# A change to a kernel

A Trainium2 kernel in raw Bass. Each change is traced through the code before it is run; then its result is given, and at the end why.

## The inputs

From the reference program:

~~~python
D_MODEL = 1024
BATCH = 1
SEQ = 256
DEPTH = 1
CHUNK = 64
EPS = 1e-6
LRU_WIDTH = D_MODEL
LRU_HEADS = 8
LRU_HEAD_DIM = LRU_WIDTH // LRU_HEADS
LRU_CONV = 4
LRU_C = 8.0
CONV_WIDTH = D_MODEL
CONV_GROUPS = 8
CONV_K = 3
N_BRANCHES = 2
IN_COLS = 2 * LRU_WIDTH + 3 * CONV_WIDTH + N_BRANCHES * D_MODEL
PEER_HEADS = 8
PEER_NKEYS = 128
PEER_N = PEER_NKEYS * PEER_NKEYS
PEER_DKEY = 256
PEER_HALF = PEER_DKEY // 2
PEER_TOPK = 16
PEER_BLOCK = 128
DEPTH_2 = 2
N_MIXERS = 4
ROPE_THETA = 500000.0
Q_BLOCK = 128
LN_EPS = 1e-5
RMS_EPS = 1e-6
MAX_POS_OFFSET = 4096
DIFF_HEADS = 8
DIFF_HEAD_DIM = 64
FOX_HEADS = 16
FOX_HEAD_DIM = 64
MLA_HEADS = 16
MLA_NOPE = 64
MLA_ROPE = 32
MLA_V = 64
MLA_Q_RANK = 384
MLA_KV_RANK = 256
MOBA_HEADS = 16
MOBA_HEAD_DIM = 64
MOBA_BLOCK = 256
MOBA_TOPK = 3
MOBA_Q_CHUNK = 32
PARTIAL_ROT = 64 // 4
D_FF = 2816
CONV_WIDTH_2 = 3
DEEPNORM_ALPHA = (2 * DEPTH_2) ** 0.25
DEEPNORM_BETA = (8 * DEPTH_2) ** -0.25
_drawn_inputs = setup_inputs
def setup_inputs(seed=0):
    out = dict(first_inputs(seed))
    for name, value in second_inputs(seed + 1).items():
        if name != "x":
            out[name + "_2"] = value
    return out
def setup_inputs(seed=0):
    import zlib
    import numpy as np
    out = dict(_drawn_inputs(seed))
    spreads = {}
    factors = {'b_a': 37.703,
     'b_x': 25.341,
     'diff_lambda_q2_2': 8.0,
     'diff_lambda_k2_2': 8.0,
     'diff_subln_g_2': 86.277,
     'ffn_conv_b_2': 8.0,
     'diff_lambda_q1_2': 64.0,
     'diff_lambda_k1_2': 8.0}
    for name, (base, spread) in spreads.items():
        noise = np.random.default_rng([zlib.crc32(name.encode()), seed]).standard_normal(out[name].shape)
        drawn = base * np.exp(spread * noise) if base else spread * noise
        out[name] = __import__('jax').numpy.asarray(drawn.astype(out[name].dtype))
    for name, factor in factors.items():
        out[name] = (out[name] * factor).astype(out[name].dtype)
    return out
~~~

## The kernel

This version passes the check below. Parts that the changes do not touch are left out, as marked.

~~~python
import math
from contextlib import ExitStack
import numpy as np
import concourse.bass as bass
from concourse import mybir
F32 = mybir.dt.float32
F32R = mybir.dt.float32r
I32 = mybir.dt.int32
U32 = mybir.dt.uint32
ALU = mybir.AluOpType
ACT = mybir.ActivationFunctionType
AX = mybir.AxisListType
SEQ, D = 256, 1024
PARTS = 128
TB = SEQ // PARTS
KC = D // PARTS
HALF = 512
# ... lines 18 to 20 left out
D_FF = 2816
FF_CHUNKS = D_FF // PARTS
# ... lines 23 to 31 left out
IDENT, PERM, IOTA, FREQ, HSEL = 0, 128, 256, 384, 385
# ... lines 33 to 46 left out
        self.it, self.per = None, 0
    def enter(self, it, per, rounds_before=0):
        self.it, self.per = it, per
# ... lines 50 to 53 left out
        self.base, self.n, self.it = self.start + rounds * self.per, 0, None
# ... lines 55 to 63 left out
    def link(self, ins):
        self.step(ins)
        self.wait()
# ... lines 67 to 70 left out
RING = 4
def start_of(phase):
    count = 0
# ... lines 74 to 78 left out
class Piece:
    def __init__(self, phase, k, it=0, per=0):
        assert per % RING == 0 or isinstance(it, int)
        self.n = (start_of(phase) if phase else 0) + k
        self.it, self.per = it, per
        if isinstance(it, int):
            self.n, self.it, self.per = self.n + it * per, 0, 0
    @property
    def slot(self):
        return self.n % RING
    @property
    def before(self):
        return self.n // RING if isinstance(self.it, int) else self.it * (self.per // RING) + self.n // RING
    @property
    def count(self):
        return self.n // RING + 1 if isinstance(self.it, int) else self.it * (self.per // RING) + (self.n // RING + 1)
    @property
    def held(self):
        return HELD.get(self.n) if isinstance(self.it, int) else None
    @property
    def passed_by(self):
        return sum(1 for n in HELD if n < self.n and n % RING == self.slot)
    @property
    def free(self):
        return self.before - self.passed_by
    @property
    def done(self):
        return self.count - self.passed_by
    @property
    def loads(self):
        return 16 * self.count if isinstance(self.it, int) else self.it * (16 * self.per // RING) + 16 * (self.n // RING + 1)
    def later(self, k):
        p = Piece(None, 0)
        p.n, p.it, p.per = self.n + k, self.it, self.per
        return p
# ... lines 114 to 119 left out
def piece_u(j, it=0):
    return Piece("expert", j if j < 3 else 2 * j - 2, it, 8)
def piece_v(j, it=0):
    return Piece("expert", 2 * j + 3, it, 8) if j < LATE - 3 else Piece("expert", j + LATE, it, 4)
def piece_gate(l, n, it=0):
    return Piece(f"ffn{l}", 3 * n - 1 if n else 0, it, 12)
def piece_up(l, n, it=0):
    return Piece(f"ffn{l}", 3 * n if n else 1, it, 12)
def piece_out(l, n, it=0):
# ... lines 129 to 137 left out
def build(nc, x, w_mix, w_gate, w_out, w_query, keys, u_tab, v_tab, diff_qk, diff_v, diff_out,
# ... lines 139 to 141 left out
    with ctx:
# ... lines 143 to 147 left out
        high = sb("high", [PARTS, RING * D], F32R)
        low = sb("low", [PARTS, RING * D], F32R)
        h_tok = sb("h_tok", [PARTS, TB * D])
        x_parts = sb("x_parts", [PARTS, 2 * KC * SEQ], F32R)
        xh, xl = x_parts[:, 0:KC * SEQ], x_parts[:, KC * SEQ:]
# ... lines 153 to 170 left out
        with ExitStack() as over_arena:
# ... lines 172 to 174 left out
            late_high, late_low = (over(f"late_{part}", HOLD * D) for part in ("high", "low"))
# ... lines 176 to 178 left out
            held_high, held_low = (over(f"held_{part}", HOLD * D) for part in ("high", "low"))
        with ExitStack() as over_arena:
            def over(name, n, dt=F32R):
                return over_arena.enter_context(nc.sbuf_tensor(name, [PARTS, n], dt))
            over("below_merged", 4096, F32)
            merged_h, merged_l = (over(f"merged_{part}", KC * SEQ) for part in ("h", "l"))
        arena = sb("arena", [PARTS, ARENA])
# ... lines 186 to 198 stand in the diff
        def cols(t, p, lo=0, n=D):
            return t[:, p.slot * D + lo:p.slot * D + lo + n]
        def w_high(p, lo=0, n=D):
            if p.held is None:
                return cols(high, p, lo, n)
            where, i = p.held
            return {"late": late_high, "held": held_high}[where][:, i * D + lo:i * D + lo + n]
        def w_low(p, lo=0, n=D):
            if p.held is None:
                return cols(low, p, lo, n)
            where, i = p.held
            return {"late": late_low, "held": held_low}[where][:, i * D + lo:i * D + lo + n]
        def y_parts(n, count):
            if n < count - HOLD:
                return chunk_of(yh, n % 2), chunk_of(yl, n % 2)
            i = n - (count - HOLD)
# ... lines 215 to 219 left out
        def chunk_of(t, k):
            return t[:, k * SEQ:(k + 1) * SEQ]
# ... lines 222 to 231 left out
        def turned_part(t, n):
            return t[:, :].rearrange("p (c t) -> p c t", c=KC)[:, 4 * (n % 2):4 * (n % 2) + 4, n // 2 * PARTS:(n // 2 + 1) * PARTS]
        ident = consts[:, IDENT:IDENT + PARTS]
# ... lines 235 to 246 left out
        tmp = part(18944, TB * D)
# ... lines 248 to 267 left out
        qs = part(0, 4 * SEQ)
# ... lines 269 to 281 left out
        xf = part(13312, KC * SEQ)
# ... lines 283 to 301 left out
        gate_sum = [part(1600 + 256 * n, 256) for n in range(2)]
        up_sum = [part(2112 + 256 * n, 256) for n in range(2)]
        fbias = spare[:, 2 * FF_CHUNKS * 4:2 * FF_CHUNKS * 4 + 32]
        gate, gate_e, log_gate, gate_t2, gate_t3 = (part(14592 + 64 * n, 64) for n in range(5))
# ... lines 306 to 320 left out
        slot_loaded, slot_high, slot_low, slot_done = (
            [sem(f"slot_{what}{s}") for s in range(RING)] for what in ("loaded", "high", "low", "done"))
# ... lines 323 to 328 left out
        turned_high, xc_high, merged_high, coef_high = (
            sem(n) for n in ("turned_high", "xc_high", "merged_high", "coef_high"))
# ... lines 331 to 335 left out
        normed, turned, xT_ready = sem("normed"), sem("turned"), sem("xT_ready")
# ... lines 337 to 342 left out
        q_summed = sem("q_summed")
        q_ready, score_done, sc_ready, sc_used = (sem(n) for n in ("q_ready", "score_done", "sc_ready", "sc_used"))
# ... lines 345 to 352 left out
        xf_ready, early_done, early_gelu, early_weighed = (
            sem(n) for n in ("xf_ready", "early_done", "early_gelu", "early_weighed"))
# ... lines 355 to 367 left out
        ffn_sems = [{n: sem(f"ffn{l}_{n}") for n in ("gate_half", "up_half", "conv_ready", "silu_ready", "hid_ready", "hid_high", "hid_low")} for l in range(2)]
# ... lines 369 to 373 left out
        def opening(it):
            return isinstance(it, int) and it == 0
# ... lines 376 to 426 left out
        def _(sp):
            def load(p, src, n=D):
                if not (isinstance(p.before, int) and p.before == 0):
                    sp.wait_ge(slot_low[p.slot], p.before)
                sp.dma_start(cols(raw, p, 0, n), src).then_inc(slot_loaded[p.slot], 16)
# ... lines 432 to 440 left out
            for b in range(TB):
                sp.dma_start(h_tok[:, b * D:b * D + HALF], x[:, b, 0:HALF]).then_inc(x_loaded[b], 16)
# ... lines 443 to 448 left out
            for it, early in enumerate(EARLY_OF_ROUND):
# ... lines 450 to 461 left out
                if it == 0:
                    sp.wait_ge(h_ready, TB)
                    sp.dma_start(h_saved, h_tok[:, :]).then_inc(h_kept, 16)
# ... lines 465 to 490 left out
            def attention_weights(kind, v_src, qk_src, out_src):
                if kind == "fox":
# ... lines 493 to 495 left out
                    sp.wait_ge(slot_low[p.slot], p.before)
                    sp.dma_start(by_head[:, :, 0:16], from_head[:, :, 0:16]).then_inc(forget_loaded, 16)
                    sp.dma_start(by_head[:, :, 16:], from_head[:, :, 0:PARTS - 16]).then_inc(slot_loaded[p.slot], 16)
# ... lines 499 to 536 left out
            for n in range(2 * TB):
                sp.wait_ge(normed, 6 * 2 * TB + n + 1)
                sp.dma_start(out[:, n // 2, n % 2 * HALF:(n % 2 + 1) * HALF], h_tok[:, n * HALF:(n + 1) * HALF]).then_inc(stored, 16)
            sp.wait_ge(stored, 16 * 2 * TB)
        @block.gpsimd
        def _(pool):
# ... lines 543 to 553 left out
            pool.wait_ge(slot_high[second.slot], 1)
            pool.tensor_tensor(cols(low, second), cols(raw, second), cols(high, second).bitcast(F32), ALU.subtract).then_inc(slot_low[second.slot], 1)
# ... lines 556 to 573 left out
        def _(a):
            chain = Chain(a, act_steps)
            for b in range(TB):
                a.dma_start(h_tok[:, b * D + HALF:(b + 1) * D], x[:, b, HALF:D]).then_inc(x_loaded[b], 16)
# ... lines 578 to 591 left out
            def norm(k, k_turn, next_pieces, centred=True, gain=None):
# ... lines 593 to 595 left out
                evacuate_turned(k_turn, (0, 1), gain)
                sum_squares(k, 1, centred)
                evacuate_turned(k_turn, (2, 3), gain)
            def take_high(p, n=D):
                a.wait_ge(slot_loaded[p.slot], p.loads)
                if isinstance(p.before, int) and p.n == start_of("fox_f"):
                    a.wait_ge(forget_loaded, 16)
                if p.held is None and not (isinstance(p.before, int) and p.before == 0):
                    a.wait_ge(slot_done[p.slot], p.free)
                a.activation(w_high(p, 0, n), cols(raw, p, 0, n), ACT.Copy).then_inc(slot_high[p.slot], 1)
            def ahead(p, n=D):
                if p.n + RING < TOTAL:
                    take_high(p.later(RING), n)
            def evacuate_turned(k, quarters, gain=None):
# ... lines 610 to 620 stand in the diff
            a.activation(stats[:, 46:47], stats[:, 47:48], ACT.Square)
            for b in range(TB):
                sum_squares(0, b, False)
            take_high(Piece("mix", 0))
            a.wait_ge(params_loaded, 16)
            for n in range(4):
# ... lines 627 to 629 left out
                for c in (2 * n, 2 * n + 1):
                    ins = a.activation(chunk_of(xh, c), bank(4 + n, c % 2 * SEQ, SEQ), ACT.Copy, scale=params[:, c * NP + G1:c * NP + G1 + 1])
# ... lines 632 to 639 left out
            def merged_high_part(c):
                a.wait_ge(merged_ready, c + 1)
                a.activation(at(merged_h, c * SEQ, SEQ), at(arena, M_OUT + c * SEQ, SEQ), ACT.Copy).then_inc(merged_high, 1)
            def mix_round(c, last=False):
                later = not opening(c)
                piece = [Piece("mix", g, c, 8) for g in range(8)]
# ... lines 646 to 650 left out
                a.activation(vb_sb, bank(1, 0, SEQ), ACT.Copy).then_inc(vb_ready, 1)
                a.wait_ge(xc_ready, c + 1)
                if later:
                    a.wait_ge(slot_done[3], piece[7].later(-8).count)
                a.activation(chunk_of(yh, 0), xc, ACT.Copy).then_inc(xc_high, 1)
# ... lines 656 to 689 left out
            norm(1, 1, [Piece("query", 2), Piece("query", 3)], False, G2)
            early = 0
            for it in range(4):
                for q in range(4):
                    p = Piece("query", 4 * it + q)
# ... lines 695 to 701 stand in the diff
                if it >= 2:
                    a.wait_ge(sc_used, it - 1)
                for b in range(TB):
                    ins = a.activation(sc[it % 2][:, b * HALF:(b + 1) * HALF], bank(2 * (it % 2) + b), ACT.Copy)
                ins.then_inc(sc_ready, 1)
                for early in range(early, early + EARLY_OF_ROUND[it]):
                    a.wait_ge(early_done, early + 1)
                    a.activation(part((FIRST_NATIVE + early) * SEQ, SEQ), bank(4 + early % 4, 0, SEQ), ACT.Gelu_apprx_tanh
                                 ).then_inc(early_gelu, 1)
                early += 1
            a.wait_ge(shifted_ready, 1)
            a.activation(sel[:, 0:SEQ], sel[:, 0:SEQ], ACT.Exp).then_inc(exp_ready, 1)
            def lead_gelu(k):
                p = piece_staged(k)
                a.wait_ge(slot_done[p.slot], p.done)
# ... lines 717 to 722 left out
            a.activation(yh[:, 0:SEQ], bank(0, SEQ, SEQ), ACT.Copy).then_inc(chosen_ready, 1)
            a.activation(weight, bank(0, 0, SEQ), ACT.Copy).then_inc(chosen_ready, 1)
# ... lines 725 to 727 left out
            a.activation(yh[:, SEQ:], bank(1, 0, SEQ), ACT.Copy).then_inc(chosen_ready, 1)
# ... lines 729 to 745 left out
            for n in range(GROUPS):
# ... lines 747 to 750 left out
                a.activation(weights_of(n, 0, j_end), scattered(n)[:, :, 0:j_end], ACT.Copy).then_inc(w_written, 1)
                if n + 2 < GROUPS:
                    act_hots(n + 2)
                if n % 2 == 1:
# ... lines 755 to 758 left out
                    a.wait_ge(slot_done[p.slot], p.done)
# ... lines 760 to 769 left out
            def coef_high_part(j, it=0, first=False):
                if j < LATE:
                    a.wait_ge(coef_ready, it * 4 + (j + 1))
                if not first and j < NKEYS - HOLD:
                    p = piece_v(j - 2, it)
                    a.wait_ge(slot_done[p.slot], p.done)
                a.activation(y_parts(j, NKEYS)[0], coefficients(j, it), ACT.Copy).then_inc(coef_high, 1)
# ... lines 777 to 799 left out
            def turned_group_high(k, g):
                a.wait_ge(turned, 4 * k + g + 1)
                a.activation(xh[:, g * HALF:(g + 1) * HALF], bank(GROUP_BANKS[g]), ACT.Copy, scale=subln_column).then_inc(turned_high, 1)
            def attention(kind, s, k_turn):
                if kind == "diff":
# ... lines 805 to 810 left out
                    a.activation(ident_r, ident, ACT.Copy).then_inc(mask_high, 1)
                if kind == "fox":
# ... lines 813 to 816 left out
                    a.activation(ones_r, ones[0:32, :], ACT.Copy).then_inc(ones_high, 1)
                for k in range(2 if kind == "diff" else 1, KC):
                    ahead(Piece(f"{kind}_v", k))
                    if kind == "fox" and k == 3:
                        a.wait_ge(c16_ready, 1)
                        a.activation(c_rounded, c16, ACT.Copy).then_inc(c_high, 1)
# ... lines 823 to 828 left out
                def qk_out(it, e):
                    k_piece = Piece(f"{kind}_qk", 2 * e + 1, it, 4)
                    a.wait_ge(slot_done[k_piece.slot], k_piece.done)
                    if not opening(it):
                        a.wait_ge(s["rope_done" if kind == "diff" else "scores_done"], it * 2 + (e - 1))
                    a.activation(qk[e], bank(qk_bank(kind, it, e)), ACT.Copy).then_inc(s["qk_ready"], 1)
                def exponentials(it, e):
                    a.wait_ge(s["max_ready"], it * 2 + (e + 1))
                    for m in range(4):
                        n = keys_of(m % 2)
                        src = bank(2 * e + m // 2, m % 2 * SEQ, n) if kind == "diff" else sm[:, m * SEQ:m * SEQ + n]
# ... lines 840 to 890 left out
                def pair_of_fox(it, e, last=False):
# ... lines 892 to 903 left out
                    a.activation(chunk_of(oh, n1 - 1), bank(7, 0, SEQ), ACT.Copy).then_inc(s["o_high"], 1)
# ... lines 905 to 921 left out
                        ahead(Piece("fox_qk", n))
                    exponentials(0, 0)
                    all_pairs(a, pair_of_fox, unrolled=True)
            def ffn(l):
                s = ffn_sems[l]
# ... lines 927 to 938 stand in the diff
                        p = piece_out(l, n - 2, it)
                        a.wait_ge(slot_done[p.slot], p.done)
                    a.activation(y_parts(n, FF_CHUNKS)[0], hid[n % 2], ACT.Copy).then_inc(s["hid_high"], 1)
                def step(n, it):
                    if n + 1 < FF_CHUNKS:
                        hidden(n + 1, it, first=(opening(it) and n == 0))
# ... lines 945 to 948 left out
            norm(3, 4, [piece_up(0, 1).later(-1), piece_up(0, 1)])
            load_rows(3, 2)
            ffn(0)
            norm(4, 5, [piece_value("fox", 2)])
            load_rows(5, 2)
            attention("fox", att_sems[1], 6)
            norm(5, 6, [piece_up(1, 1).later(-1), piece_up(1, 1)])
            load_rows(7, 2)
            ffn(1)
            for b in range(TB):
# ... lines 959 to 970 stand in the diff
                    pe.matmul(bank(b, 3 * PARTS, PARTS), ident, ident, start=True, stop=True)
            def products(dst, left, right, start, stop):
                pe.matmul(dst, left[1], right[0], start=start, stop=False)
                pe.matmul(dst, left[0], right[1], start=False, stop=False)
                return pe.matmul(dst, left[0], right[0], start=False, stop=stop)
            def project_in(p, dst, opens=False):
                pe.wait_ge(slot_low[p.slot], p.count)
                for k in range(KC):
                    if opens and k % 2 == 0:
                        pe.wait_ge(xT_ready, k // 2 + 1)
                    ins = products(dst, (cols(high, p, k * PARTS, PARTS), cols(low, p, k * PARTS, PARTS)),
                                   (chunk_of(xh, k), chunk_of(xl, k)), k == 0, k == KC - 1)
                ins.then_inc(slot_done[p.slot], 1)
            both = x_parts[:, :].rearrange("p (h k t) -> p h k t", h=2, k=KC)
            def project_in_halves(p, b):
                pe.wait_ge(slot_low[p.slot], p.count)
                for k in range(KC):
                    pe.matmul(bank(b).rearrange("p (h t) -> p h t", h=2), cols(high, p, k * PARTS, PARTS), both[:, :, k, :],
# ... lines 989 to 1005 stand in the diff
                if last:
                    for half in range(2):
                        cs, dst = (half * HALF, HALF), bank(2 * t + half)
                        pe.matmul(dst, src_low[:, xs], w_high(p, *cs), start=False, stop=False)
                        pe.matmul(dst, src_high[:, xs], w_low(p, *cs), start=False, stop=False)
                        pe.matmul(dst, src_high[:, xs], w_high(p, *cs), start=False, stop=True).then_inc(tile_done[t], 1)
                    return
                for half in range(2):
                    pe.matmul(bank(2 * t + half), src_low[:, xs], w_high(p, half * HALF, HALF), start=first, stop=False)
                for half in range(2):
                    pe.matmul(bank(2 * t + half), src_high[:, xs], w_low(p, half * HALF, HALF), start=False, stop=False)
                for half in range(2):
                    ins = pe.matmul(bank(2 * t + half), src_high[:, xs], w_high(p, half * HALF, HALF), start=False, stop=stop)
                return ins
            def project_out(p, src_high, src_low, k, first, stop=False):
                for t in range(TB):
                    ins = project_tile(p, t, src_high, src_low, k, first, False, stop)
                ins.then_inc(slot_done[p.slot], 1)
# ... lines 1024 to 1035 left out
            def mix_round(c):
# ... lines 1037 to 1044 left out
                gate = Piece("mix", 7, c, 8)
                pe.wait_ge(xc_low, c + 1)
                pe.wait_ge(slot_low[gate.slot], gate.count)
                if later:
                    pe.wait_ge(ri_ready, c)
                for n in range(2):
                    ins = products(bank(5, n * SEQ, SEQ), (cols(high, gate, n * PARTS, PARTS), cols(low, gate, n * PARTS, PARTS)),
                                   (chunk_of(yh, 0), chunk_of(yl, 0)), True, True)
                ins.then_inc(slot_done[gate.slot], 1)
# ... lines 1054 to 1058 left out
                project_out(Piece("mix_out", k), merged_h, merged_l, k, k == 0)
            for t in range(TB):
                for k in range(KC - HOLD, KC):
                    if t == 1 and k == KC - 1:
                        turn(tmp, 1, (0, 1))
# ... lines 1064 to 1088 stand in the diff
                                        keysT[:, (4 * it + q) * PARTS:(4 * it + q + 1) * PARTS], start=True, stop=True)
                ins.then_inc(score_done, 1)
                if it == 0:
                    pe.wait_ge(xf_ready, 1)
                for early in range(early, early + EARLY_OF_ROUND[it]):
                    pe.wait_ge(early_loaded[early % 4], 16 * (early // 4 + 1))
                    if early >= 4:
                        pe.wait_ge(early_gelu, early - 3)
                    for k in range(KC):
                        ins = pe.matmul(bank(4 + early % 4, 0, SEQ), early_u[early % 4][:, k * PARTS:(k + 1) * PARTS],
                                        chunk_of(xf, k), start=(k == 0), stop=(k == KC - 1))
                    ins.then_inc(early_done, 1)
                early += 1
            pe.wait_ge(early_gelu, NATIVE)
# ... lines 1103 to 1149 left out
            def values_of_diff():
                p = [Piece("diff_v", k) for k in range(KC)]
                pe.wait_ge(xT_ready, 4 * 2 + 1)
# ... lines 1153 to 1157 left out
                pe.wait_ge(xT_ready, 4 * 2 + 3)
                for k in range(4):
                    project_tile(p[k], 1, xh, xl, k, k == 0, False).then_inc(slot_done[p[k].slot], 1)
                pe.wait_ge(xT_ready, 4 * 2 + 4)
                for k in range(4, KC):
                    project_out(p[k], xh, xl, k, False, k == KC - 1)
            def forget_tile(t):
                p = Piece("fox_f", 0)
                pe.wait_ge(slot_low[p.slot], p.count)
# ... lines 1167 to 1171 left out
            def values_of_fox():
# ... lines 1173 to 1175 left out
                pe.wait_ge(xT_ready, 4 * 5 + 1)
# ... lines 1177 to 1181 left out
                pe.wait_ge(xT_ready, 4 * 5 + 2)
                forget_tile(0)
                turn(h_tok, 4, (3,))
                pe.wait_ge(xT_ready, 4 * 5 + 3)
                for k in range(3):
                    if k == 2:
                        pe.wait_ge(xT_ready, 4 * 5 + 4)
                        forget_tile(1).then_inc(slot_done[Piece("fox_f", 0).slot], 1)
                    project_tile(p[k], 1, xh, xl, k, k == 0, False).then_inc(slot_done[p[k].slot], 1)
# ... lines 1191 to 1198 left out
            def attention(kind, s, k_turn):
# ... lines 1200 to 1216 left out
                def scores(it, e, opened=False):
                    src = (qkr if kind == "diff" else qk)[e]
# ... lines 1219 to 1231 left out
                def turn_group(g):
# ... lines 1233 to 1235 left out
                    else:
                        pe.wait_ge(xT_ready, 4 * k_turn + g - 1)
# ... lines 1238 to 1243 left out
                def output(k, t):
# ... lines 1245 to 1249 left out
                    else:
                        pe.wait_ge(xT_ready, 4 * k_turn + k // 2 + 1)
# ... lines 1252 to 1254 left out
                    if t == 1 and p.held is None:
                        ins.then_inc(slot_done[p.slot], 1)
# ... lines 1257 to 1350 left out
                project(0, 1, 0)
                project(0, 1, 1)
                scores(0, 0)
                all_pairs(pe, pair, unrolled=(kind == "fox"))
            def ffn(l, k_turn):
# ... lines 1356 to 1373 stand in the diff
                        project_out(piece_out(l, n, it), *y_parts(n, FF_CHUNKS), 0, first=(opening(it) and n == 0))
                    elif n > FF_CHUNKS - HOLD:
                        held_out(n - 1, 0)
                def held_out(n, t):
                    pe.wait_ge(s["hid_low"], n + 1)
                    project_tile(piece_out(l, n), t, *y_parts(n, FF_CHUNKS), 0, first=False, last=(n == FF_CHUNKS - 1))
                ffn_steps(pe, step)
                held_out(FF_CHUNKS - 1, 0)
                for n in range(FF_CHUNKS - HOLD, FF_CHUNKS):
# ... lines 1383 to 1388 left out
        def _(v):
            chain = Chain(v, dve_steps)
            link = chain.link
            def take_low(p, n=D):
                v.wait_ge(slot_high[p.slot], p.count)
                v.tensor_tensor(w_low(p, 0, n), cols(raw, p, 0, n), w_high(p, 0, n).bitcast(F32), ALU.subtract
                                ).then_inc(slot_low[p.slot], 1)
            def ahead(p, n=D):
                if p.n + RING < TOTAL:
                    take_low(p.later(RING), n)
            def low_of(dst, src, src_high):
                return v.tensor_tensor(dst, src, src_high.bitcast(F32), ALU.subtract)
            def evacuate_turned(k, quarters, gain=None):
# ... lines 1402 to 1412 stand in the diff
            def log1p_of_exp(dst, e, t):
                z, z2 = t
                link(v.tensor_scalar(z, e, 2.0, None, ALU.add))
                link(v.reciprocal(z, z))
                link(v.tensor_tensor(z, z, e, ALU.mult))
                link(v.tensor_tensor(z2, z, z, ALU.mult))
                link(v.tensor_scalar(dst, z2, 1.0 / 15.0, None, ALU.mult))
                for n in (13, 11, 9, 7, 5, 3):
                    link(v.scalar_tensor_tensor(out=dst, in0=dst, scalar=1.0 / n, in1=z2, op0=ALU.add, op1=ALU.mult))
                link(v.scalar_tensor_tensor(out=dst, in0=dst, scalar=1.0, in1=z, op0=ALU.add, op1=ALU.mult))
                link(v.tensor_scalar(dst, dst, 2.0, None, ALU.mult))
# ... lines 1424 to 1428 left out
            def scale(k, b, quarters=None):
                v.wait_ge(rstd_ready, TB * k + b + 1)
                for n in quarters or (2 * b, 2 * b + 1):
                    hs = slice(n * HALF, (n + 1) * HALF)
                    v.tensor_scalar(tmp[:, hs], h_tok[:, hs], rstd[:, b:b + 1], None, ALU.mult).then_inc(normed, 1)
# ... lines 1434 to 1484 left out
            for n in range(4):
# ... lines 1486 to 1489 left out
                ins.then_inc(xT_ready, 1)
# ... lines 1491 to 1512 left out
            def merged_low_part(c):
                v.wait_ge(merged_high, c + 1)
                low_of(at(merged_l, c * SEQ, SEQ), at(arena, M_OUT + c * SEQ, SEQ), at(merged_h, c * SEQ, SEQ)).then_inc(merged_low, 1)
            def mix_round(c, last=False):
# ... lines 1517 to 1521 left out
                piece = [Piece("mix", g, c, 8) for g in range(8)]
                v.wait_ge(slot_done[0], piece[0].count)
# ... lines 1524 to 1536 left out
                low_of(chunk_of(yl, 0), xc, chunk_of(yh, 0)).then_inc(xc_low, 1)
# ... lines 1538 to 1547 left out
                v.wait_ge(slot_done[3], piece[3].count)
# ... lines 1549 to 1580 left out
            v.tensor_reduce(lam2, pairs, AX.X, ALU.add).then_inc(lamdot_ready, 1)
# ... lines 1582 to 1599 left out
            def add_mixed(b):
                for n in (2 * b, 2 * b + 1):
                    v.wait_ge(tile_done[b], n % 2 + 1)
                    h = h_tok[:, n * HALF:(n + 1) * HALF]
# ... lines 1604 to 1608 left out
            add_mixed(1)
            evacuate_turned(1, (0,), G2)
            variance(1, 1, EPS_RMS)
            evacuate_turned(1, (1,), G2)
            scale(1, 1)
# ... lines 1614 to 1626 stand in the diff
                v.wait_ge(sc_ready, it + 1)
                for q in range(4 * it, 4 * it + 4):
                    ahead(Piece("query", q))
                tiles = [(b, q) for b in range(TB) for q in range(4)]
                def scores(b, q):
# ... lines 1632 to 1742 left out
            def sum_halves(j, it=0, first=False):
                p = piece_u(j, it)
                v.wait_ge(slot_done[p.slot], p.done)
                if not first:
                    v.wait_ge(gelu_ready, it * 4 + (j - 1))
                v.tensor_reduce(u_sum[j % 2], halves(4 + j % 4), AX.X, ALU.add).then_inc(u_summed, 1)
# ... lines 1749 to 1751 left out
            def coef_low_part(j, it=0):
                v.wait_ge(coef_high, it * 4 + (j + 1))
                y_high, y_low = y_parts(j, NKEYS)
                low_of(y_low, coefficients(j, it), y_high).then_inc(coef_low, 1)
# ... lines 1756 to 1819 left out
            def attention(kind, s, k_turn):
                v_done = 0
                if kind == "fox":
                    v.wait_ge(mask_loaded, 16)
                    ahead(Piece("fox_v", 0))
                    v.wait_ge(slot_done[Piece("fox_f", 0).slot], Piece("fox_f", 0).done)
# ... lines 1826 to 1828 left out
                    v.scalar_tensor_tensor(out=gate_e, in0=gate, scalar=-1.0, in1=gate, op0=ALU.mult, op1=ALU.max).then_inc(fz_ready, 1)
# ... lines 1830 to 1833 left out
                    v.tensor_tensor(gate, gate, log_gate, ALU.subtract).then_inc(gate_ready, 1)
# ... lines 1835 to 1856 left out
                def turned_group_low(g):
                    v.wait_ge(turned_high, 4 * k_turn + g + 1)
                    cs = slice(g * HALF, (g + 1) * HALF)
                    v.scalar_tensor_tensor(out=xl[:, cs], in0=bank(GROUP_BANKS[g]), scalar=subln_column, in1=xh[:, cs].bitcast(F32),
                                           op0=ALU.mult, op1=ALU.subtract).then_inc(xT_ready, 1)
# ... lines 1862 to 1875 left out
                def low_before(it, e):
                    n = it * 2 + e
                    v.wait_ge(s["o_high"], n)
                    low_of(chunk_of(ol, n - 1), bank(7, 0, SEQ), chunk_of(oh, n - 1)).then_inc(s["o_ready"], 1)
                def maxima(it, e):
                    v.wait_ge(s["scores_done"], it * 2 + (e + 1))
                    if kind == "diff":
                        both = ps[:, 2 * e * HALF:(2 * e + 2) * HALF].rearrange("p (m k) -> p m k", m=2)
# ... lines 1884 to 1887 left out
                    else:
                        both = ps[:, 2 * e * HALF:(2 * e + 2) * HALF].rearrange("p (m k) -> p m k", m=2)
# ... lines 1890 to 1978 left out
            def ffn(l):
                s = ffn_sems[l]
                def hidden(n, it=0):
                    e = n % 2
                    gate, up = gate_sum[e], up_sum[e]
# ... lines 1984 to 1990 stand in the diff
                                                     in1=conv[e][:, k:], op0=ALU.mult, op1=ALU.add)
                        if k == 1:
                            link(ins)
# ... lines 1994 to 2000 stand in the diff
                        ahead(piece_up(l, n, it))
                    v.wait_ge(s["hid_high"], it * 4 + (n + 1))
                    y_high, y_low = y_parts(n, FF_CHUNKS)
                    low_of(y_low, hid[e], y_high).then_inc(s["hid_low"], 1)
                    if n == FF_CHUNKS - 1:
                        ahead(piece_up(l, n, it))
                def step(n, it):
                    if n + 1 < FF_CHUNKS:
# ... lines 2009 to 2014 left out
            layer_norm(3, 4, [], [piece_up(0, 1).later(-1), piece_up(0, 1)])
# ... lines 2016 to 2018 left out
            layer_norm(5, 6, [], [piece_up(1, 1).later(-1), piece_up(1, 1)])
# ... lines 2020 to 2104 left out
~~~

## The check

Each version is built for the chip and then run in the instruction-level simulator with its race detector on. The run must end, and the outputs must be finite and agree with the reference within bounds. A version can fail by a data race, a semaphore race, a deadlock, NaN or inf, wrong values, a read of memory that it has not written, or a refusal by the build. The simulator fills memory that was never written with NaN and refuses most reads of bytes that still belong to an earlier tile.

## Change 1, to the kernel above

~~~diff
--- before.py
+++ after.py
@@ -186,13 +186,11 @@
         ps = ctx.enter_context(nc.psum_tensor("ps", [PARTS, 8 * HALF], F32))
         def bank(b, lo=0, n=HALF):
             return ps[:, b * HALF + lo:b * HALF + lo + n]
-        def by_tile_and_half(b):
-            return bank(b).rearrange("p (t h n) -> p t h n", t=TB, h=2)
+        def turned_bank(k, n):
+            return bank(n - 2 if k in (1, 4, 6) and n >= 2 else 4 + n)
         def tiles_of(t):
             return t.rearrange("p (t n) -> p t n", t=TB)
-        def half_of(b, h, n, it):
-            if isinstance(it, int) and it == 0 and n == 0:
-                return by_tile_and_half(b)[:, :, h]
+        def half_of(b, h):
             return tiles_of(bank(b, h * SEQ, SEQ))
         def halves(b):
             return bank(b).rearrange("p (h t) -> p t h", h=2)
@@ -610,11 +608,11 @@
                 for n in quarters:
                     a.wait_ge(turned, 4 * k + n + 1)
                     if gain is None:
-                        ins = a.activation(turned_part(xh, n), bank(4 + n).rearrange("p (c t) -> p c t", c=4), ACT.Copy)
+                        ins = a.activation(turned_part(xh, n), turned_bank(k, n).rearrange("p (c t) -> p c t", c=4), ACT.Copy)
                     else:
                         for i in range(4):
                             c = 4 * (n % 2) + i
-                            ins = a.activation(turned_part(xh, n)[:, i], bank(4 + n, i * PARTS, PARTS), ACT.Copy,
+                            ins = a.activation(turned_part(xh, n)[:, i], turned_bank(k, n)[:, i * PARTS:(i + 1) * PARTS], ACT.Copy,
                                                scale=params[:, c * NP + gain:c * NP + gain + 1])
                     ins.then_inc(turned_high, 1)
             a.wait_ge(pool_ready, 1)
@@ -695,7 +693,7 @@
                     a.wait_ge(slot_done[p.slot], p.done)
                     if it >= 1:
                         a.wait_ge(score_done, it)
-                    if it >= 1 or q >= 2:
+                    if it >= 1:
                         a.activation(qs[:, q * SEQ:(q + 1) * SEQ], bank(4 + q, 0, SEQ), ACT.Copy).then_inc(q_ready, 1)
                     ahead(p)
                 a.wait_ge(score_done, it + 1)
@@ -927,12 +925,12 @@
                 def hidden(n, it=0, first=False):
                     e = n % 2
                     a.wait_ge(slot_done[piece_gate(l, n, it).slot], piece_gate(l, n, it).done)
-                    a.activation(tiles_of(gate_sum[e]), half_of(4 + 2 * e, 1, n, it), ACT.Copy).then_inc(s["gate_half"], 1)
+                    a.activation(tiles_of(gate_sum[e]), half_of(4 + 2 * e, 1), ACT.Copy).then_inc(s["gate_half"], 1)
                     ahead(piece_gate(l, n, it))
                     a.wait_ge(s["conv_ready"], it * 4 + (n + 1))
                     a.activation(act[n % 2], conv[n % 2], ACT.Silu).then_inc(s["silu_ready"], 1)
                     a.wait_ge(slot_done[piece_up(l, n, it).slot], piece_up(l, n, it).done)
-                    a.activation(tiles_of(up_sum[e]), half_of(5 + 2 * e, 1, n, it), ACT.Copy).then_inc(s["up_half"], 1)
+                    a.activation(tiles_of(up_sum[e]), half_of(5 + 2 * e, 1), ACT.Copy).then_inc(s["up_half"], 1)
                     ahead(piece_up(l, n, it))
                     a.wait_ge(s["hid_ready"], it * 4 + (n + 1))
                     if not first and n < FF_CHUNKS - HOLD:
@@ -959,12 +957,12 @@
                 sum_squares(6, b, True)
         @block.tensor
         def _(pe):
-            def turn(src, norm, quarters):
+            def turn(src, norm, quarters, k_turn=0):
                 for n in quarters:
                     pe.wait_ge(normed, 2 * TB * norm + n + 1)
                     for i in range(4):
                         c = 4 * n + i
-                        ins = pe.transpose(bank(4 + n, i * PARTS, PARTS), src[:, c * PARTS:(c + 1) * PARTS], ident)
+                        ins = pe.transpose(turned_bank(k_turn, n)[:, i * PARTS:(i + 1) * PARTS], src[:, c * PARTS:(c + 1) * PARTS], ident)
                     ins.then_inc(turned, 1)
             def keep_warm(b, n):
                 for _ in range(n):
@@ -989,17 +987,32 @@
                               start=(k == 0), stop=False)
                     ins = pe.matmul(bank(b, 0, SEQ), cols(low, p, k * PARTS, PARTS), chunk_of(xh, k), start=False, stop=(k == KC - 1))
                 ins.then_inc(slot_done[p.slot], 1)
-            def project_in_tile(p, b, t, k_turn):
+            def project_high_part(p, b, t, half, k_turn):
+                pe.wait_ge(slot_high[p.slot], p.count)
+                pe.wait_ge(xT_ready, 4 * k_turn + 2 * t + half + 1)
+                ts = slice(t * PARTS, (t + 1) * PARTS)
+                dst = bank(b).rearrange("p (h t) -> p h t", h=2)[:, :, ts]
+                for k in range(4 * half, 4 * half + 4):
+                    pe.matmul(dst, cols(high, p, k * PARTS, PARTS), both[:, :, k, ts], start=(k == 0 and t == 0), stop=False)
+            def project_low(p, b):
                 pe.wait_ge(slot_low[p.slot], p.count)
-                dst = by_tile_and_half(b)[:, t]
-                ts = slice(t * PARTS, (t + 1) * PARTS)
                 for k in range(KC):
-                    if k % 4 == 0:
-                        pe.wait_ge(xT_ready, 4 * k_turn + 2 * t + k // 4 + 1)
-                    pe.matmul(dst, cols(high, p, k * PARTS, PARTS), both[:, :, k, ts], start=(k == 0), stop=False)
-                    ins = pe.matmul(dst[:, 0], cols(low, p, k * PARTS, PARTS), both[:, 0, k, ts], start=False, stop=(k == KC - 1))
-                if t == TB - 1:
-                    ins.then_inc(slot_done[p.slot], 1)
+                    ins = pe.matmul(bank(b, 0, SEQ), cols(low, p, k * PARTS, PARTS), chunk_of(xh, k), start=False, stop=(k == KC - 1))
+                ins.then_inc(slot_done[p.slot], 1)
+            def project_four(pieces, src, norm, k_turn):
+                for n in (0, 2, 3):
+                    project_high_part(pieces[n], 4 + n, 0, 0, k_turn)
+                pe.wait_ge(xT_ready, 4 * k_turn + 2)
+                project_high_part(pieces[1], 5, 0, 0, k_turn)
+                for n, p in enumerate(pieces):
+                    if n == 2:
+                        turn(src, norm, (2, 3), k_turn)
+                    project_high_part(p, 4 + n, 0, 1, k_turn)
+                for n, p in enumerate(pieces):
+                    project_high_part(p, 4 + n, 1, 0, k_turn)
+                for n, p in enumerate(pieces):
+                    project_high_part(p, 4 + n, 1, 1, k_turn)
+                    project_low(p, 4 + n)
             def project_tile(p, t, src_high, src_low, k, first, last, stop=False):
                 pe.wait_ge(slot_low[p.slot], p.count)
                 xs = slice(k * SEQ + t * PARTS, k * SEQ + (t + 1) * PARTS)
@@ -1064,25 +1077,20 @@
                     pe.wait_ge(merged_low, k + 1)
                     project_tile(Piece("mix_out", k), t, merged_h, merged_l, k, False, k == KC - 1)
             keep_warm(6, 7)
-            project_in_tile(Piece("query", 0), 4, 0, 1)
-            turn(tmp, 1, (2, 3))
-            project_in_tile(Piece("query", 1), 5, 0, 1)
-            project_in_tile(Piece("query", 0), 4, 1, 1)
-            project_in_tile(Piece("query", 1), 5, 1, 1)
+            project_four([Piece("query", n) for n in range(4)], tmp, 1, 1)
             pe.wait_ge(keys_loaded, 16)
             early = 0
             for it in range(4):
-                for q in range(0 if it else 2, 4):
-                    if it >= 1:
-                        pe.wait_ge(early_gelu, early - 4 + q + 1)
+                for q in range(0 if it else 4, 4):
+                    pe.wait_ge(early_gelu, early - 4 + q + 1)
                     project_in(Piece("query", 4 * it + q), bank(4 + q, 0, SEQ))
                 if it >= 2:
                     pe.wait_ge(sc_ready, it - 1)
                 for q in range(4):
-                    if it == 0 and q < 2:
+                    if it == 0:
                         pe.wait_ge(q_summed, q + 1)
                     else:
-                        pe.wait_ge(q_ready, 4 * it + q - 1)
+                        pe.wait_ge(q_ready, 4 * it + q - 3)
                     for t in range(TB):
                         ins = pe.matmul(bank(2 * (it % 2) + t, q * PARTS, PARTS),
                                         qs[:, q * SEQ + t * PARTS:q * SEQ + (t + 1) * PARTS],
@@ -1356,18 +1364,13 @@
                 s = ffn_sems[l]
                 turn(h_tok, 3 + 2 * l, (0, 1))
                 keep_warm(6, 4)
-                project_in_tile(piece_gate(l, 0), 4, 0, k_turn)
-                turn(h_tok, 3 + 2 * l, (2, 3))
-                project_in_tile(piece_up(l, 0), 5, 0, k_turn)
-                project_in_tile(piece_gate(l, 0), 4, 1, k_turn)
-                project_in_tile(piece_up(l, 0), 5, 1, k_turn)
+                project_four([piece(l, n) for n in range(2) for piece in (piece_gate, piece_up)], h_tok, 3 + 2 * l, k_turn)
                 def gate_and_up(n, it=0):
                     project_in_halves(piece_gate(l, n, it), 4 + 2 * (n % 2))
                     project_in_halves(piece_up(l, n, it), 5 + 2 * (n % 2))
                 def step(n, it):
-                    if n + 1 < FF_CHUNKS:
-                        if not (opening(it) and n == 0):
-                            pe.wait_ge(s["hid_ready"], it * 4 + n)
+                    if n + 1 < FF_CHUNKS and not (opening(it) and n == 0):
+                        pe.wait_ge(s["hid_ready"], it * 4 + n)
                         gate_and_up(n + 1, it)
                     if n < FF_CHUNKS - HOLD:
                         pe.wait_ge(s["hid_low"], it * 4 + (n + 1))
@@ -1402,11 +1405,11 @@
                 for n in quarters:
                     v.wait_ge(turned_high, 4 * k + n + 1)
                     if gain is None:
-                        ins = low_of(turned_part(xl, n), bank(4 + n).rearrange("p (c t) -> p c t", c=4), turned_part(xh, n))
+                        ins = low_of(turned_part(xl, n), turned_bank(k, n).rearrange("p (c t) -> p c t", c=4), turned_part(xh, n))
                     else:
                         for i in range(4):
                             c = 4 * (n % 2) + i
-                            ins = v.scalar_tensor_tensor(out=turned_part(xl, n)[:, i], in0=bank(4 + n, i * PARTS, PARTS),
+                            ins = v.scalar_tensor_tensor(out=turned_part(xl, n)[:, i], in0=turned_bank(k, n)[:, i * PARTS:(i + 1) * PARTS],
                                                          scalar=params[:, c * NP + gain:c * NP + gain + 1],
                                                          in1=turned_part(xh, n)[:, i].bitcast(F32), op0=ALU.mult, op1=ALU.subtract)
                     ins.then_inc(xT_ready, 1)
@@ -1614,13 +1617,13 @@
             evacuate_turned(1, (2, 3), G2)
             for c in range(KC - 2, KC):
                 ahead(Piece("mix_out", c))
-            for q in range(2):
+            for q in range(4):
+                if q == 2:
+                    v.wait_ge(xT_ready, 8)
+                    v.tensor_tensor(xf, xh[:, :].bitcast(F32), xl[:, :].bitcast(F32), ALU.add).then_inc(xf_ready, 1)
                 p = Piece("query", q)
                 v.wait_ge(slot_done[p.slot], p.done)
-                v.tensor_reduce(tiles_of(qs[:, q * SEQ:(q + 1) * SEQ]), by_tile_and_half(4 + q).rearrange("p t h n -> p t n h"),
-                                AX.X, ALU.add).then_inc(q_summed, 1)
-            v.wait_ge(xT_ready, 8)
-            v.tensor_tensor(xf, xh[:, :].bitcast(F32), xl[:, :].bitcast(F32), ALU.add).then_inc(xf_ready, 1)
+                v.tensor_reduce(qs[:, q * SEQ:(q + 1) * SEQ], halves(4 + q), AX.X, ALU.add).then_inc(q_summed, 1)
             top4 = top1.rearrange("p (b q k) -> p b q k", b=TB, q=4)
             idx4 = idxf.rearrange("p (b q k) -> p b q k", b=TB, q=4)
             for it in range(4):
@@ -1984,7 +1987,7 @@
                     p = fpst[e]
                     v.tensor_copy(p, at(ffn_params, it * 16 + (l * FF_CHUNKS + n) * 4, 4))
                     v.wait_ge(s["gate_half"], it * 4 + (n + 1))
-                    link(v.tensor_tensor(tiles_of(gate), tiles_of(gate), half_of(4 + 2 * e, 0, n, it), ALU.add))
+                    link(v.tensor_tensor(tiles_of(gate), tiles_of(gate), half_of(4 + 2 * e, 0), ALU.add))
                     link(v.tensor_scalar(conv[e], gate, p[:, 2:3], p[:, 3:4], ALU.mult, ALU.add))
                     for k in (1, 2):
                         ins = v.scalar_tensor_tensor(out=conv[e][:, k:], in0=gate[:, :SEQ - k], scalar=p[:, 2 - k:3 - k],
@@ -1994,7 +1997,7 @@
                     ins.then_inc(s["conv_ready"], 1)
                     ahead(piece_gate(l, n, it))
                     v.wait_ge(s["up_half"], it * 4 + (n + 1))
-                    link(v.tensor_tensor(tiles_of(up), tiles_of(up), half_of(5 + 2 * e, 0, n, it), ALU.add))
+                    link(v.tensor_tensor(tiles_of(up), tiles_of(up), half_of(5 + 2 * e, 0), ALU.add))
                     v.wait_ge(s["silu_ready"], it * 4 + (n + 1))
                     v.tensor_tensor(hid[e], act[e], up, ALU.mult).then_inc(s["hid_ready"], 1)
                     if n < FF_CHUNKS - 1:
~~~

### Trace

Step 1. Inventory, in diff order.
- Helpers: `by_tile_and_half` goes. `turned_bank(k, n)` gives banks 0,1 for n = 2,3 when k is 1, 4 or 6, else 4+n. `half_of(b, h)` loses its special case.
- ACT `evacuate_turned` reads `turned_bank`.
- ACT query round 0 no longer writes `qs` for q = 2,3 (`q_ready`).
- ACT ffn `hidden` reads the plain half layout of banks 4 to 7.
- PE `turn` gains `k_turn=0`.
- PE `project_in_tile` becomes `project_high_part`, `project_low`, `project_four` (`slot_high`, `slot_low`, `xT_ready`, `slot_done`, banks 4 to 7).
- PE query: all four pieces go through `project_four`; `q_summed` and `q_ready` counts change.
- PE ffn: gate and up of n = 0,1 go through `project_four`; step 0 no longer calls `gate_and_up(1)`.
- DVE `evacuate_turned` reads `turned_bank`; the query loop sums four pieces, with `xf` moved between q = 1 and 2; ffn reads the plain layout.

Step 2. Do writer and readers of turned quarters agree on the bank? The calls for quarters 0,1 use the default `k_turn=0`, giving 4 and 5, which is what any k gives for n < 2. Quarters 2,3 come from `turn(src, norm, (2, 3), k_turn)` with 1 for query, and the ffn's `k_turn`. ACT uses `norm(1, 1, ...)`, `norm(3, 4, ...)`, `norm(5, 6, ...)`: k = 1, 4, 6. The PE call sites of ffn are left out, but the old `xT_ready` arithmetic needs the same 4 and 6. The fox call `turn(h_tok, 4, (3,))` has default 0 and its reader k = 5: both give bank 7. They match.

Step 3. Are banks 0,1 free when quarters 2,3 are written there? For query they hold mix_out tile 0 (`bank(2 * t + half)`). `turn` waits `normed` >= 4+3 = 7, incremented by DVE `scale(1, 1)`. That stands after `add_mixed(1)`; tile 0 must already have been added for `normed` 5 and 6, whose values came from it. DVE is strict FIFO, and the wait at 7 covers those reads. For the ffns, `normed` >= 15 or 23 comes from DVE after the previous residual is in `h_tok`. Next writers: scores of round 0 start banks 0,1 after `project_four` has waited `xT_ready` >= 8; ffn `project_out` of n = 0 likewise follows 4k+4. DVE raises that after `turned_high`, so ACT's read is finished too.

Step 4. Bank sharing inside `project_four`, k_turn = 1. First calls: piece 0 to bank 4, piece 2 to bank 6, piece 3 to bank 7, all waiting `xT_ready` >= 5. Bank 4 held quarter 0 and is evacuated by then. Bank 5 still holds quarter 1, and `pe.wait_ge(xT_ready, 4 * k_turn + 2)` precedes piece 1 in bank 5. Banks 6,7 hold no quarter now; `keep_warm` in bank 6 is PE's own write. While ACT or DVE read banks 0 and 1 later, PE writes only 4 to 7. ACT on quarter n+1 and DVE on n use different banks. What of older readers of banks 6 and 7, now overwritten sooner, after `xT_ready` 4k+1 instead of `normed` 4k-ish+3? The fox attention's bank 7 copies, `oh` by ACT and `ol` by DVE, feed the final output products before the residual and norm. That chain lies before `normed` and so before this wait. Any mix readers of those banks would be in left-out lines; the merged parts they would lead to precede mix_out, which precedes all this.

Step 5. Accumulation bits. `start=(k == 0 and t == 0)`: for bank 4 the first matmul clears the whole bank's bits and writes columns 0..127 and 256..383. k = 1..7 at t = 0 add. At t = 1, k = 0 there is no start; columns 128..255 and 384..511 have clear bits, so they overwrite, then k = 1..7 add. Does anything clear or set bits between? The transposes in the middle go to banks 0,1, and `keep_warm` lies before. `project_low` adds low times xh onto columns 0..255, all set. Result: half 0 = wh·xh + wl·xh, half 1 = wh·xl, the same sums as `project_in_halves`. The PSUM page of the Trainium skill gives exactly this rule: the first start clears the bank, later groups overwrite on disjoint columns.

Step 6. Shapes. `dst` is [128, 2, 128], `both[:, :, k, ts]` is [128, 2, 128]; 256 columns in one bank. `halves(4 + q)` is [128, 256, 2], reduced on X to [128, 256], the `qs` slice. `tiles_of(bank(b, h*SEQ, SEQ))` matches `tiles_of(gate)`. Engines and memories are legal; DVE has one PSUM input in each.

Step 7. Operands. High parts wait `slot_high[p.slot]` >= `p.count`, which ACT raises on `take_high` completing; the same count DVE uses. Low parts wait `slot_low`. x parts: quarter 2t+half covers chunks 4*half.. of tile t (`turned_part`), and the wait is 4k+2t+half+1, raised by DVE after xl. `project_low` reads all xh, with 4k+4 already waited. Overwrite of `high` or `low` slots waits `slot_done`, raised once per piece by the last low matmul; the TensorE page has matmuls complete in order.

Step 8. Does PE now need high of pieces 2,3 before ACT reaches them? `norm(1, 1, [Piece("query", 2), Piece("query", 3)])` and `[piece_up(0,1).later(-1), piece_up(0,1)]`, indices 2,3, name them. The three lines 593 to 595 stand before the evacuation of (0, 1) and are left out; the only remaining printed statements of `norm` do not use `next_pieces`, so the take must be there, ahead of the evacuation. No cycle follows. Low of query 2,3: DVE `ahead(Piece("mix_out", c))` for c = 6,7 gives index +4, query 2,3, placed after evacuation (2,3) and before the first `slot_done` wait. PE waits for them only at the very end. Low of ffn 2,3 belongs to `layer_norm`'s list and waits only `slot_high`.

Step 9. Counts. ACT raises `q_ready` only from it = 1: after it = 1, q = 0 it is 1; PE waits 4+0-3 = 1. it = 3, q = 3: 12 and 12. Round 0: `q_summed` 1..4 against q+1. Early matmuls start in banks 4.. after `q_summed` 4 and `xf_ready`; all four sums are read. `range(4, 4)` in round 0 is empty, so dropping the `if it >= 1` changes nothing. `xf` reads xh and xl after `xT_ready` 8 and raises `xf_ready` before q = 2; PE needs nothing from DVE in between.

Step 10. ffn steps. Step 0 skips both wait and `gate_and_up(1)`; pieces 2,3 sit in banks 6,7, where 4+2*(1%2) and 5+2 look. Step 1 waits `hid_ready` >= 1, then overwrites banks 4,5 after DVE's last read of n = 0. Symbolic rounds are unchanged. ACT reads bank 4 after gate 0's `slot_done` while PE writes 5, 6, 7; DVE reads bank 4 only after `gate_half`. That pair never meets.

Step 11. Weighing. No fault was found. The riskiest access is the start-less t = 1 write beside an open t = 0 group, closed by `start=(k == 0 and t == 0)`; next are banks 0,1 for quarters 2,3, closed by `pe.wait_ge(normed, 2 * TB * norm + n + 1)`. The residual doubt is in left-out lines: order inside `norm`, and earlier readers of banks 6,7. The forecast is a pass.

Verdict before the run: it passes the check (chance of passing: 86 in 100).

### Result

The version passed the check. It also gave the right result on a Trainium2 chip.

## Why change 1 passed

A near version failed with a data race:

~~~text
PsumBankConflict: PSUM bank conflict (core 0): PE WRITE(ps) and the earlier Activation READ(ps) both use PSUM bank 5, partitions 0-31, and nothing orders them: the earlier instruction is Activation instruction #189 and engine PE is only synchronized with Activation instructions through #185.
Prior Instruction I-1379 : ACT Activation out=[dt.float32r@x_parts_set+1792:[[4096, 128], [1, 128]]] in=[dt.float32@ps_set+2944:[[4096, 128], [1, 128]], 0, dt.float32@params_set+131:[[136, 128], [1, 1]], 0] func=ActivationFunctionType.Copy  update:S[turned_high]++1
[cut]
~~~

From that version to this one:

~~~diff
--- before.py
+++ after.py
@@ -1001,6 +1001,8 @@
                 ins.then_inc(slot_done[p.slot], 1)
             def project_four(pieces, src, norm, k_turn):
-                for n, p in enumerate(pieces):
-                    project_high_part(p, 4 + n, 0, 0, k_turn)
+                for n in (0, 2, 3):
+                    project_high_part(pieces[n], 4 + n, 0, 0, k_turn)
+                pe.wait_ge(xT_ready, 4 * k_turn + 2)
+                project_high_part(pieces[1], 5, 0, 0, k_turn)
                 for n, p in enumerate(pieces):
                     if n == 2:
~~~

The place most easily broken is bank 5. It holds transposed quarter 1 until ACT and then DVE have evacuated it, and `project_four` reuses it for piece 1.

In the near version the loop called `project_high_part(p, 4 + n, 0, 0, k_turn)` for every n. Besides `slot_high`, that call waits only for `xT_ready` at `4 * k_turn + 1`, which means quarter 0. PE could therefore write bank 5 during the read of quarter 1.

The message shows this. The ACT read at offset 2944 is 5·512+384, the fourth 128-column block of bank 5. Its output offset 1792 is chunk 7 of tile 0, so it belongs to quarter 1. PE is ordered only through #185, four instructions before #189, which fits the last read of quarter 0.

Here pieces 0, 2 and 3 go first into banks 4, 6 and 7, and `pe.wait_ge(xT_ready, 4 * k_turn + 2)` stands before `project_high_part(pieces[1], 5, 0, 0, k_turn)`. DVE raises that count after waiting on `turned_high`, so both reads are over.

Banks 6 and 7 hold no quarter because `turned_bank` moves quarters 2 and 3 to banks 0 and 1.

The deciding rule is in the message and on the PSUM page: two engines may not access one bank and quadrant unordered, whatever the columns.

The trace in hindsight. The forecast was right. Step 4 decided it, naming bank 5, quarter 1 and the wait before piece 1.

Two wordings of step 4 are false. It says that PE writes only banks 4 to 7 while ACT or DVE read banks 0 and 1, but `turn` raises `turned` after each quarter, so PE can write quarter 3 into bank 1 while ACT reads quarter 2 in bank 0; the banks differ, so this is harmless. Step 4 also has "`normed` 4k-ish+3", but the old wait is `2 * TB * norm + n + 1`, which is 4·norm+3: 7 for the query and 15 and 23 for the two ffns, while 4k+3 with k = 4 would be 19. The argument does not depend on it.

Step 11 ranks the start-less t = 1 write as riskiest, though the near run broke at bank 5.

Step 8's place for `take_high` in `norm`, step 3's tile 0 additions and step 4's earlier users of banks 6 and 7 rested on left-out lines. The pass does not show those lines, but it shows that none of these points fails in the simulator, and the chip gave the right result.

To carry over. When a matmul group is hoisted above the remaining evacuations of transposed quarters, list which quarter each destination bank still holds. Check that the count waited for covers that bank's quarter, not only the quarter the matmul reads.
